# A change to a kernel

A Trainium2 kernel in raw Bass. Each change is traced through the code before it is run; then its result is given, and at the end why.

## The inputs

From the reference program:

~~~python
D_MODEL = 1024
BATCH = 1
SEQ = 1024
DEPTH = 2
PE_DIM = 256
HEAD_DIM = 64
ROPE_THETA = 10000.0
ATT_WIDTH = 3 * D_MODEL // 8
ATT_HEADS = ATT_WIDTH // HEAD_DIM
Q_RANK = D_MODEL // 4
IDX_HEADS = 8
IDX_DIM = 64
TOPK_MAX = 256
Q_BLOCK = 128
RWKV_WIDTH = 3 * D_MODEL // 8
RWKV_HEADS = RWKV_WIDTH // HEAD_DIM
DECAY_RANK = 64
ICLR_RANK = 64
GATE_RANK = 128
GN_EPS = 64e-5
POOL_WINDOWS = (2, 4, 8, 16)
POOL_WIDTH = D_MODEL - ATT_WIDTH - RWKV_WIDTH
POOL_GROUP = POOL_WIDTH // len(POOL_WINDOWS)
A_SIZES = (Q_RANK, HEAD_DIM, HEAD_DIM, IDX_DIM, IDX_HEADS)
B_SIZES = (RWKV_WIDTH, RWKV_WIDTH, RWKV_WIDTH, DECAY_RANK, ICLR_RANK, GATE_RANK)
A_COLS = sum(A_SIZES)
B_COLS = sum(B_SIZES)
N_IN = A_COLS + B_COLS + POOL_WIDTH
MIX_WIDTH = ATT_WIDTH + RWKV_WIDTH + POOL_WIDTH
D_FF = 4 * D_MODEL
ALPHA = (2 * DEPTH) ** 0.25
BETA = (8 * DEPTH) ** -0.25
LN_EPS = 1e-5
RMS_EPS = 1e-6
kernel_name = 'hymba_dsa_rwkv7_pool_deepnorm'
~~~

The reference program's inputs, by name, type and shape:

~~~text
x: float32 [1, 1024, 1024]
p: float32 [2, 1, 1024, 256]
positions: int32 [1, 1024]
ln_emb_g: float32 [1024]
ln_emb_b: float32 [1024]
w_in: float32 [2, 1024, 2120]
w_uq: float32 [2, 256, 384]
w_uqi: float32 [2, 256, 512]
attn_norm_g: float32 [2, 384]
rwkv_mu: float32 [2, 1408]
rwkv_w0: float32 [2, 384]
rwkv_w2: float32 [2, 64, 384]
rwkv_a0: float32 [2, 384]
rwkv_a2: float32 [2, 64, 384]
rwkv_g2: float32 [2, 128, 384]
rwkv_k_k: float32 [2, 384]
rwkv_k_a: float32 [2, 384]
rwkv_r_k: float32 [2, 6, 64]
rwkv_lnx_g: float32 [2, 384]
rwkv_lnx_b: float32 [2, 384]
pool_w: float32 [2, 4, 64, 64]
pool_scale: float32 [2, 256]
w_out: float32 [2, 1024, 1024]
ln1_g: float32 [2, 1024]
ln1_b: float32 [2, 1024]
mlp_w1: float32 [2, 1024, 4096]
mlp_w2: float32 [2, 4096, 1024]
pe_proj: float32 [2, 256, 1024]
pe_gate: float32 [2, 1024, 1024]
pe_gate_b: float32 [2, 1024]
ln2_g: float32 [2, 1024]
ln2_b: float32 [2, 1024]
~~~

## The kernel

This version passes the check below. Parts that the changes do not touch are left out, as marked.

~~~python
from contextlib import ExitStack
import numpy as np
import concourse.bass as bass
from concourse import mybir
F32 = mybir.dt.float32
F32R = mybir.dt.float32r
I32 = mybir.dt.int32
ALU = mybir.AluOpType
ACT = mybir.ActivationFunctionType
ds = bass.ds
P = 128
DM = 1024
S = 1024
DEPTH = 2
KT = DM // P
HALF = 512
# ... lines 17 to 27 left out
FB = 8
FT = DFF // FB // P
# ... lines 30 to 63 left out
GAP = 2
N_F = 2 * FT
N_WOUT, N_GATE, N_MLP = KT, KT + GAP, FB * N_F
W_LAYER = ZW + N_WOUT + N_GATE + N_MLP
MLP0 = ZW + N_WOUT + N_GATE
# ... lines 69 to 110 left out
    before, after = dict(zip(TOP_ORDER, [1] + TOP_ORDER)), dict(zip(TOP_ORDER, TOP_ORDER[1:]))
# ... lines 112 to 116 left out
        if after.get(b) in after:
# ... lines 118 to 142 left out
def trunk(nc, xT, pT, pos, w_in, w_uq, w_lr, w_pool, w_out, w_gate, w_pe, w_1, w_2, par, emb, con1, con2, out):
    cs_dram = nc.dram_tensor("cs_scratch", (2, P, S), F32, kind="Internal").ap()
    with ExitStack() as ctx:
        def sb(name, shape, scope=ctx, dt=F32):
            return scope.enter_context(nc.sbuf_tensor(name, shape, dt))
        def sem(name):
            return ctx.enter_context(nc.semaphore(name))
# ... lines 150 to 157 left out
        ident, block_ones, mean_ones, causal = cc("ident"), cc("block"), cc("mean"), cc("causal")
# ... lines 159 to 170 left out
        PZ = sb("PZ", [P, 2, S])
# ... lines 172 to 202 left out
        KA = sb("KA", [P, 3, S], m)
        LP = sb("LP", [P, 3, S], m)
# ... lines 205 to 213 left out
        KN = sb("KN", [P, 2, 3, NB // 2, 2], pre)
        pre.close()
        loop = ExitStack()
        PX = sb("PX", [P, 3, 2, CH + 1], loop)
        PI = sb("PI", [P, 3, P], loop)
        AR = sb("AR", [P, 3, 2, P], loop)
# ... lines 220 to 235 left out
        MT = sb("MT", [P, 3, P], loop)
# ... lines 237 to 245 left out
        Y = sb("Y", [P, KT, S], m)
        WH = sb("WH", [P, 2, KT, P], m, F32R)
        WL = sb("WL", [P, 2, KT, P], m, F32R)
        out_only = ExitStack()
        ML = sb("ML", [P, KT, S], out_only, F32R)
        out_only.close()
        SQ = sb("SQ", [P, 4, HALF], m)
        STD = sb("STD", [P, 2, HALF], m)
        RST = sb("RST", [P, 2, HALF], m)
        PE_IN = sb("PE_IN", [P, 2, S], m)
        PEW = sb("PEW", [P, KT, 2, P], m)
        RB = sb("RB", [P, 4, HALF], m)
        m.close()
        banks = [ctx.enter_context(nc.psum_tensor(f"bank{i}", [P, HALF], F32)) for i in range(4)]
        wide1 = ctx.enter_context(nc.psum_tensor("wide1", [P, 2 * HALF], F32))
        wide2 = ctx.enter_context(nc.psum_tensor("wide2", [P, 2 * HALF], F32))
        BK_ = [banks[0][:, :], banks[1][:, :], banks[2][:, :], banks[3][:, :], wide1[:, 0:HALF], wide1[:, HALF:],
               wide2[:, 0:HALF], wide2[:, HALF:]]
        WIDE = [wide1, wide2]
        NARROW = [BK_[2], BK_[3]]
        w_landed = [sem(f"w_landed{i}") for i in range(RING)]
        w_used = sem("w_used")
        tables_landed, uqi_landed, uq_landed = sem("tables_landed"), sem("uqi_landed"), sem("uq_landed")
        par_landed, dup_landed, rwkv_landed, pe_landed = (
            sem(n) for n in ("par_landed", "dup_landed", "rwkv_landed", "pe_landed"))
        x_landed = [sem(f"x_landed{i}") for i in range(2)]
        pos_landed, con_landed, cs_stored, out_stored = (
            sem(n) for n in ("pos_landed", "con_landed", "cs_stored", "out_stored"))
        met = sem("met")
        passed = sem("passed")
        MEETS = 4
# ... lines 277 to 283 stand in the diff
        wide_uses, narrow_uses, turned_uses = ([], []), [], []
        for kind, b, h in plan:
            if kind in ("lg", "s", "pt"):
                wide_uses[h % 2].append((kind, b, h))
            elif kind == "rms":
                for c in range(3):
                    wide_uses[c % 2].append(("o", c))
            elif kind in ("iq", "q"):
                turned_uses.append((kind, b))
            elif kind == "vt" or (kind == "pv" and h == 0):
                narrow_uses.append((kind, b))
        zbank = [Bank(sem(f"z_full{i}"), sem(f"z_free{i}"), [i for i in range(ZW) if i != KIKSW])
                 for i in range(2)]
        wide = [Bank(sem(f"wide_full{i}"), sem(f"wide_free{i}"), wide_uses[i]) for i in range(2)]
        narrow = Bank(sem("narrow_full"), sem("narrow_free"), narrow_uses, [("pv", b) for b in range(NB)])
        turned = Bank(sem("turned_full"), sem("turned_free"), turned_uses)
        swapped = {"kik": sem("kik_swapped"), "iq": sem("iq_swapped"), "q": sem("q_swapped")}
        rotated = {"iq": sem("iq_rotated"), "q": sem("q_rotated")}
        nth_rotation = {use: [u for u in turned_uses if u[0] == use[0]].index(use) for use in turned_uses}
        n_rotations = {kind: sum(u[0] == kind for u in turned_uses) for kind in ("iq", "q")}
        def rotations(L, use):
            return L * n_rotations[use[0]] + nth_rotation[use]
        def swap_halves(e, dst, src, done):
            for lo in range(0, P, HD):
                for to, frm in ((lo, lo + HD // 2), (lo + HD // 2, lo)):
                    e.dma_start(dst[to:to + HD // 2], src[frm:frm + HD // 2]).then_inc(done, 16)
        kik_done, relu_used, scores_ready, topk_done, bias_ready = (
            sem(n) for n in ("kik_done", "relu_used", "scores_ready", "topk_done", "bias_ready"))
        max_ready, probs_ready, pv_done, sumsq_ready, rms_std, rms_done = (
            sem(n) for n in ("max_ready", "probs_ready", "pv_done", "sumsq_ready", "rms_std", "rms_done"))
        weights_ready, weighted = sem("weights_ready"), sem("weighted")
# ... lines 315 to 322 left out
        prep = [Bank(sem(f"prep_full{i}"), sem(f"prep_free{i}"), prep_uses[i]) for i in range(4)]
        prep_no = {u: n % 2 for n, u in enumerate(prep_seq)}
        tanh_done, key_sq, key_norm = (sem(n) for n in ("tanh_done", "key_sq", "key_norm"))
# ... lines 326 to 336 left out
        rb = [Bank(sem(f"rw_full{i}"), sem(f"rw_free{i}"), loop_uses[i]) for i in range(8)]
        px_ones, exps_ready, v_staged, r_copied, tilde_ready, masked, decay_used, seeds_ready = (
            sem(n) for n in ("px_ones", "exps_ready", "v_staged", "r_copied", "tilde_ready", "masked", "decay_used",
# ... lines 340 to 356 left out
        post_full, post_vector, post_scalar = (sem(n) for n in ("post_full", "post_vector", "post_scalar"))
        y_rstd = sem("y_rstd")
        y_sq, y_scaled, y_affine, bonus_in, bonus_half = (
            sem(n) for n in ("y_sq", "y_scaled", "y_affine", "bonus_in", "bonus_half"))
# ... lines 361 to 367 left out
        N_DENSE = FT + KT
        D_USES = (N_WOUT + KT + FB * N_DENSE) // 2
        d_full = [sem(f"d_full{i}") for i in range(4)]
        d_free = [sem(f"d_free{i}") for i in range(4)]
        pe_full = [sem(f"pe_full{i}") for i in range(4)]
        pe_free = [sem(f"pe_free{i}") for i in range(4)]
        gate_ready, relu_h, square_ready, high_ready, low_ready, w_high = (
            sem(n) for n in ("gate_ready", "relu_h", "square_ready", "high_ready", "low_ready", "w_high"))
        w_low, high_x, low_x = sem("w_low"), sem("high_x"), sem("low_x")
        m_high, m_low = sem("m_high"), sem("m_low")
        N_SPLIT = N_WOUT + KT + FB * N_F
        def split_seq(i):
            return i - ZW - (GAP if i >= MLP0 else 0)
        def last_tile(i):
# ... lines 382 to 384 left out
            return N_WOUT + KT + (j if j < FT else FT + 2 * (j - FT) + 1)
        mixed = [A3[:, i, :] for i in range(3)] + [BZ[:, BR + i, :] for i in range(3)] + [PZ[:, i, :] for i in range(2)]
        block = ctx.enter_context(nc.Block())
        def hs(hf):
            return slice(hf * HALF, (hf + 1) * HALF)
# ... lines 390 to 402 left out
        def _(e):
# ... lines 404 to 406 left out
            for hf in range(2):
                e.dma_start(Y[:, :, hs(hf)], xT[:, :, hs(hf)]).then_inc(x_landed[hf], 16)
            def weight_block(L, i):
# ... lines 410 to 412 left out
                elif i < ZW + N_WOUT:
                    src = w_out[ds(L, 1), i - ZW]
                else:
                    src = w_gate[ds(L, 1), i - ZW - N_WOUT]
                e.dma_start(WR[:, i % RING, :, :], src[0]).then_inc(w_landed[i % RING], 16)
            with e.Fori(0, DEPTH) as L:
# ... lines 419 to 427 left out
                for hf in range(2):
                    e.wait_ge(kik_done, L * 2 + (hf + 1))
                    e.dma_start(A3[HD:P, 2, hs(hf)], A3[0:HD, 2, hs(hf)]).then_inc(dup_landed, 16)
                    e.dma_start(IK2[0:HD, hs(hf)], IK2[HD:P, hs(hf)]).then_inc(dup_landed, 16)
                    if hf == 0:
                        weight_block(L, 4)
                        weight_block(L, 5)
                for i in range(6, ZW + RING):
                    weight_block(L, i)
                e.wait_ge(met, met_value(L, 0))
                for c in range(2):
                    blocks = con2[chunk(c), 0:(6 + LEVELS) * P].rearrange("p (k w) -> p k w", w=P)
                    e.dma_start(C2P[chunk(c), 0:6 + LEVELS, :], blocks[:, :, chunk(c)]).then_inc(rwkv_landed, 16)
                e.dma_start(i64, con2[:, NC2 - CH:NC2]).then_inc(rwkv_landed, 16)
                e.dma_start(LG[:, :, :], w_lr[ds(L, 1)][0, :, 2]).then_inc(rwkv_landed, 16)
                e.dma_start(LWA[:, :, :, :], w_lr[ds(L, 1)][0, :, 0:2]).then_inc(rwkv_landed, 16)
                e.dma_start(PW[:, :, :], w_pool[ds(L, 1)][0]).then_inc(rwkv_landed, 16)
                e.wait_ge(met, met_value(L, 2))
                settle(e)
                for i in range(ZW + RING, MLP0 - GAP):
                    weight_block(L, i)
                    if i == ZW + N_WOUT + 1:
                        e.wait_ge(d_full[3], L * D_USES + N_WOUT // 2)
                        settle(e)
                        e.dma_start(PE_IN[:, :, :], pT[ds(L, 1)][0]).then_inc(pe_landed, 16)
                        e.dma_start(PEW[:, :, :, :], w_pe[ds(L, 1)][0]).then_inc(pe_landed, 16)
                with e.Fori(0, FB) as f:
                    for i in range(N_F):
                        e.wait_ge(w_used, L * W_LAYER + f * N_F + (MLP0 + i + 1))
                        src = w_1 if i < FT else w_2
                        e.dma_start(WR[:, i % RING, :, :], src[ds(L * FB + f, 1), i % FT][0])\
                         .then_inc(w_landed[i % RING], 16)
            e.wait_ge(ln_out, 16 * (1 + 2 * DEPTH))
            e.dma_start(out, X[:, :, :]).then_inc(out_stored, 16)
# ... lines 462 to 473 stand in the diff
                        e.wait_ge((ln_sq, ln_sq_later)[hf], u * KT + (kt + 1))
                        e.matmul(BK_[6 + hf], mean_ones, SQ[:, 2 * hf + kt % 2, :], start=kt == 0, stop=kt == KT - 1)\
                         .then_inc(ln_sqf, 1)
            e.sem_inc(w_used, RING)
            for b in zbank + wide + [narrow, turned] + prep + rb:
                e.sem_inc(b.free, 1)
            for s in d_free + pe_free:
                e.sem_inc(s, 1)
            e.wait_ge(con_landed, 32)
            layer_norm(0, x_landed)
            e.drain().then_inc(met, 1)
            def ring_wait(L, i):
                e.wait_ge(w_landed[i % RING], L * landed_per_layer(i % RING) + landed_before(i))
            def z_half(L, i, hf):
                if hf == 0:
                    ring_wait(L, i)
                    if i == 0:
                        ring_wait(L, RING - 1)
                e.wait_ge(zbank[hf].free, zbank[hf].before(L, i))
                for kt in range(KT):
                    if i == 0:
                        e.wait_ge(ln_out, L * 32 + (hf * KT + kt + 1))
                    mm = e.matmul(BK_[hf], WR[:, i % RING, kt, :], X[:, kt, hs(hf)], start=kt == 0, stop=kt == KT - 1)
                mm.then_inc((zbank[0].full, w_used)[hf], 1 + (i == KIK and hf == 1))
            def from_cq(L, use, blk, n):
                b = use[1]
                e.wait_ge(turned.free, turned.before(L, use))
                for i in range(n):
                    for kt in range(2):
                        mm = e.matmul(NARROW[1][:, i * P:(i + 1) * P], UQ[:, blk + i, kt, :],
# ... lines 504 to 731 left out
            with e.Fori(0, DEPTH) as L:
# ... lines 733 to 767 left out
                for what, i in prep_seq:
# ... lines 769 to 772 left out
                    for hf in range(2):
                        b = prep[2 * n + hf]
                        e.wait_ge(b.free, b.before(L, (what, i)))
                        if what in "wa":
                            mm = e.matmul(BK_[2 * n + hf], LWA[:, "wa".index(what), i, :], BZ[:, BW, hs(hf)],
# ... lines 778 to 784 left out
                        else:
                            mm = e.matmul(BK_[2 * n + hf], PW[:, i, :], PZ[:, i, hs(hf)], start=True, stop=True)
# ... lines 787 to 796 left out
                for n, (what, i) in enumerate(post_seq):
                    for hf in range(2):
                        if n >= 4:
                            post_read(e, L, post_seq[n - 4], hf)
                        if what == "var":
                            e.wait_ge(y_sq, L * 6 + (2 * (NP - 1) + hf + 1))
                            mm = head_sums(post_bank((what, i), hf), G1, hf)
                        elif what == "spread":
                            e.wait_ge(y_rstd, L + 1)
                            mm = head_spread(post_bank((what, i), hf), G2, i, hf)
                        else:
                            if what == "bonus":
                                e.wait_ge(bonus_in, L * 3 + (i + 1))
                            w, x = {"mean": (block_ones, LP[:, i, hs(hf)]), "bonus": (block_ones, G3[:, i, hs(hf)]),
                                    "gate": (LG[:, i, :], BZ[:, BG, hs(hf)])}[what]
                            mm = e.matmul(post_bank((what, i), hf), w, x, start=True, stop=True)
                        mm.then_inc(post_full, 1)
                meet(e, L, 2)
                def dense(n, i, ws, high, low, kts=KT, f=0, ready=None, halves=(0, 1)):
                    e.wait_ge(w_low, L * N_SPLIT + f * N_F + (split_seq(i) + 1))
                    s = split_seq(i) % 2
                    for hf in halves:
                        b = 2 * (n % 2) + hf
                        e.wait_ge(d_free[b], L * D_USES + f * (N_DENSE // 2) + (n // 2 + 1))
                        for kt in range(kts):
                            if ready:
                                ready(kt, hf)
                            w, q = ws(kt), hs(hf)
                            e.matmul(BK_[b], WH[:, s, w, :], high[:, kt, q], start=kt == 0, stop=False)
                            e.matmul(BK_[b], WH[:, s, w, :], low[:, kt, q], start=False, stop=False)
                            mm = e.matmul(BK_[b], WL[:, s, w, :], high[:, kt, q], start=False, stop=kt == kts - 1)
                        mm.then_inc(d_full[b], 1)
                for mt in range(KT):
# ... lines 830 to 838 stand in the diff
                    if mt < 2:
                        e.wait_ge(ln_std, (L * 2 + 2) * 2)
                    e.wait_ge(pe_free[b], L * 4 + (mt // 2 + 1))
                    for kt in range(2):
                        mm = e.matmul(BK_[4 + b], PEW[:, mt, kt, :], PE_IN[:, kt, hs(hf)], start=kt == 0, stop=kt == 1)
                    mm.then_inc(pe_full[b], 1)
                    dense(N_WOUT + mt, ZW + N_WOUT + mt, lambda kt: kt, XH, XL, halves=(hf,),
                          ready=(lambda kt, hf: e.wait_ge(low_x, L * 16 + (hf * KT + kt + 1))) if mt == 0 else None)
                with e.Fori(0, FB) as f:
                    for j in range(FT):
                        dense(N_WOUT + KT + j, MLP0 + j, lambda kt: kt, XH, XL, f=f)
                    for n in range(KT):
# ... lines 851 to 859 stand in the diff
            def layer_norm(u, gain=None, offset=None, dst=None, high=None, between=None):
                for kt in range(KT):
                    e.wait_ge(ln_xc, u * 16 + (kt + 1))
                    if kt >= 2:
                        e.wait_ge(ln_sqf, u * 16 + (kt - 1))
                    e.activation(SQ[:, kt % 2, :], Y[:, kt, hs(0)], ACT.Square).then_inc(ln_sq, 1)
                for hf in range(2):
                    e.wait_ge(ln_sqf, u * 16 + KT * (hf + 1))
                    e.activation(STD[:, hf, :], BK_[6 + hf], ACT.Sqrt, bias=LN_EPS).then_inc(ln_std, 1)
                if between:
                    between()
                for n in range(2 * KT):
                    hf, kt = n // KT, n % KT
                    if high is not None:
                        e.wait_ge(ln_out, u * 16 + (n + 1))
                        e.activation(high[:, kt, hs(hf)], Y[:, kt, hs(hf)], ACT.Copy).then_inc(high_x, 1)
                    else:
                        e.wait_ge(ln_xn, u * 16 + (n + 1))
                        e.activation(dst[:, kt, hs(hf)], Y[:, kt, hs(hf)], ACT.Identity, bias=offset(kt),
                                     scale=gain(kt)).then_inc(ln_out, 1)
            def tables():
                e.wait_ge(cs_ready, 1)
                for j in range(2):
                    e.activation(BZ[:, 4 + j, :], BZ[:, 7 - j, :], ACT.Sin, scale=cc("sgn", 1) if j else 1.0)\
                     .then_inc(cos_ready, 1)
                for j in range(2):
                    e.wait_ge(cos_ready, j + 1)
                    e.dma_start(cs_dram[j], BZ[:, 4 + j, :]).then_inc(cs_stored, 16)
            layer_norm(0, lambda kt: EMB[:, kt:kt + 1], lambda kt: EMB[:, KT + kt:KT + kt + 1], X, between=tables)
            e.wait_ge(cs_stored, 32)
# ... lines 890 to 910 left out
            def rwkv_tile(T, t, more):
# ... lines 912 to 945 left out
                for c in range(2):
                    e.wait_ge(rb[4 + c].full, rb[4 + c].written(T, f"Y{c}"))
# ... lines 948 to 950 left out
            with e.Fori(0, DEPTH) as L:
                for kind, b, h in plan:
                    if kind == "z":
# ... lines 954 to 967 left out
                        e.activation(dst[:, hs(h)], BK_[h], ACT.Copy).then_inc(zbank[h].free, 1)
                        if b == KIK:
                            e.wait_ge(zbank[h].free, zbank[h].read(L, KIK))
                            settle(e)
                            swap_halves(e, PB[:, 1, hs(h)], PB[:, 0, hs(h)], swapped["kik"])
# ... lines 973 to 1014 left out
                for i in range(NP):
                    for hf in range(2):
                        e.activation(T1[:, i, hs(hf)], BZ[:, BK + i, hs(hf)], ACT.Square, scale=par_col("kk", i))\
                         .then_inc(key_sq, 1)
                e.activation(BZ[0:HD, BW, :], BZ[0:HD, BW, :], ACT.Tanh).then_inc(tanh_done, 1)
                for what, i in prep_seq:
# ... lines 1021 to 1023 left out
                    for hf in range(2):
# ... lines 1025 to 1027 left out
                        if what == "w":
                            ins = e.activation(LP[:, i, hs(hf)], ps, ACT.Sigmoid, bias=par_col("w0", i))
                        elif what == "a":
                            ins = e.activation(KA[:, i, hs(hf)], ps, ACT.Sigmoid, bias=par_col("a0", i))
                        elif what == "n":
                            ins = e.activation(KN[:, hf, :, :, :].rearrange("p i t g -> p (i t g)"),
                                               ps[:, 0:3 * NB], ACT.Sqrt)
                        else:
                            ins = e.activation(PZ[:, i, hs(hf)], ps, ACT.Copy, scale=par_col("ps", i))
                        ins.then_inc(b.free, 1)
# ... lines 1038 to 1044 left out
                for i in range(NP):
                    for hf in range(2):
                        post_read(e, L, ("mean", i), hf)
                        e.activation(G1[:, i, hs(hf)], LP[:, i, hs(hf)], ACT.Square).then_inc(y_sq, 1)
# ... lines 1049 to 1060 left out
                def split_high(L, i, f=0):
                    e.wait_ge(w_landed[i % RING], L * landed_per_layer(i % RING) + f * (16 * N_F // RING)
                              + landed_before(i))
                    if i >= MLP0 + 2:
                        n = last_tile(i - 2)
                        e.wait_ge(d_full[2 * (n % 2) + 1], L * D_USES + f * (N_DENSE // 2) + (n // 2 + 1))
                    elif i >= MLP0:
                        n = N_WOUT + KT - 2 + (i - MLP0)
                        e.wait_ge(d_full[2 * (n % 2) + 1], L * D_USES + f * (N_DENSE // 2) + (n // 2 + 1))
                    elif i >= ZW + 2:
                        n = last_tile(i - 2)
                        e.wait_ge(d_full[2 * (n % 2) + 1], L * D_USES + (n // 2 + 1))
# ... lines 1073 to 1076 left out
                for i in range(ZW + 1, ZW + N_WOUT):
                    split_high(L, i)
                for i in range(2):
                    split_high(L, ZW + N_WOUT + i)
                layer_norm(L * 2 + 1, high=XH)
                for mt in range(KT):
                    if 0 < mt < KT - 1:
                        split_high(L, ZW + N_WOUT + mt + 1)
                    for hf in range(2):
                        b = 2 * (mt % 2) + hf
                        e.wait_ge(d_full[b], L * D_USES + ((N_WOUT + mt) // 2 + 1))
                        e.activation(RB[:, b, :], BK_[b], ACT.Sigmoid, bias=par_col("gb", mt)).then_inc(gate_ready, 1)
                with e.Fori(0, FB) as f:
                    split_high(L, MLP0, f)
                    for j in range(FT):
                        split_high(L, MLP0 + j + 1, f)
                        n = N_WOUT + KT + j
                        for hf in range(2):
                            b = 2 * (n % 2) + hf
                            e.wait_ge(d_full[b], L * D_USES + f * (N_DENSE // 2) + (n // 2 + 1))
                            e.activation(RB[:, b, :], BK_[b], ACT.Relu).then_inc(relu_h, 1)
                        for hf in range(2):
                            b = 2 * (n % 2) + hf
                            e.wait_ge(square_ready, L * (2 * FT * FB) + f * (2 * FT) + (2 * j + hf + 1))
                            e.activation(HH[:, j, hs(hf)], RB[:, b, :], ACT.Copy).then_inc(high_ready, 1)
                    for j in range(FT + 1, N_F):
                        split_high(L, MLP0 + j, f)
                layer_norm(L * 2 + 2, lambda kt: par_col("l2g", kt), lambda kt: par_col("l2b", kt), X)
                meet(e, L, 3)
        @block.gpsimd
        def _(e):
            def layer_norm(u):
                for kt in range(KT):
                    e.wait_ge(ln_xc, u * 16 + (KT + kt + 1))
                    if kt >= 2:
                        e.wait_ge(ln_sqf, u * 16 + (KT + kt - 1))
                    if not isinstance(u, int):
                        settle(e)
                    y = Y[:, kt, hs(1)]
                    e.tensor_tensor(SQ[:, 2 + kt % 2, :], y, y, ALU.mult).then_inc(ln_sq_later, 1)
            layer_norm(0)
            meet(e, 0, -1)
            def shift(tile, mu, part):
# ... lines 1120 to 1124 left out
                elif part == 2:
                    e.tensor_tensor(tile[:, HALF:S], tile[:, HALF:S], d, ALU.add)
# ... lines 1127 to 1129 left out
                else:
                    e.tensor_tensor(tile[:, 0:HALF], tile[:, 0:HALF], d, ALU.add)
                e.drain()
            def scores(L, b, h):
# ... lines 1134 to 1136 left out
                e.tensor_tensor(SC[:, sl, 0:n], SC[:, sl, 0:n], R[:, w, 0:n], ALU.add).then_inc(relu_used, 1)
                e.drain()
                if h == IH - 1:
                    e.tensor_tensor(SC[:, sl, b * P:n], SC[:, sl, b * P:n], causal, ALU.add).then_inc(scores_ready, 1)
            def pool(j, part):
                z, n = PZ[:, j, :], POOL_HALO + HALF
                for hf in (1 - part,):
                    src, dst = SHT[:, 0, :], SHT[:, 1, :]
                    if hf == 1:
                        e.tensor_tensor(dst[:, 1:n], z[:, S - n + 1:S], z[:, S - n:S - 1], ALU.add)
                    else:
                        e.memset(dst[:, 0:POOL_HALO], 0.0)
                        e.tensor_copy(dst[:, POOL_HALO:POOL_HALO + 1], z[:, 0:1])
                        e.tensor_tensor(dst[:, POOL_HALO + 1:n], z[:, 1:HALF], z[:, 0:HALF - 1], ALU.add)
                    e.drain()
                    valid = 1
                    for step in (2,) if j == 0 else (2, 4, 8):
                        src, dst, valid = dst, src, valid + step
                        e.tensor_tensor(dst[:, valid:n], src[:, valid:n], src[:, valid - step:n - step], ALU.add)
                        e.drain()
                    first = 0
                    for lo, win in ((0, src), (HD, dst)):
# ... lines 1159 to 1166 left out
                        e.tensor_tensor(z[q, hs(hf)], win[q, POOL_HALO:n], z[q, hs(hf)], ALU.subtract)
                        e.drain()
            def tilde(T, t):
# ... lines 1170 to 1173 left out
                for k, src, px in ((0, KK[:, :, sl], slice(0, CH)), (1, BZ[:, BR:BR + 3, sl], slice(1, CH + 1))):
                    for p in range(NP):
                        ins = e.tensor_tensor(chunks(AR[:, p, k, :]), chunks(src[:, p, :]), PX[:, p, :, px], ALU.mult)
                    ins.then_inc(tilde_ready, 1)
# ... lines 1178 to 1180 left out
                for dst, src in ((BH, BT), (KH, KTL)):
                    for p in range(NP):
                        ins = e.tensor_tensor(chunks(dst[:, p, :]), chunks(src[:, p, :]),
                                              PX[:, p, :, CH:CH + 1].broadcast_to([P, 2, CH]), ALU.mult)
                    ins.then_inc(tilde_ready, 1)
            def rwkv_tile(T, t, more):
                am = AM[:, :, 0, :]
                for lo, hi, banks in ((0, 4, ((0, "hE"), (1, "hO"))), (4, 6, ((2, "aE"), (3, "aO")))):
# ... lines 1189 to 1196 left out
                    e.tensor_tensor(TT[:, hh, :], TT[:, hh, :], spread(i64, hi - lo), ALU.add)\
# ... lines 1198 to 1205 left out
            with e.Fori(0, DEPTH) as L:
# ... lines 1207 to 1246 left out
                for i in range(ZW, MLP0 - GAP):
                    split_low(i)
                    if i == ZW + N_WOUT + 1:
                        layer_norm(L * 2 + 1)
                with e.Fori(0, FB) as f:
                    for i in range(N_F):
                        split_low(MLP0 + i, f)
                layer_norm(L * 2 + 2)
                meet(e, L, 3)
        @block.vector
        def _(e):
            def layer_norm(u, between=None, affine=None, high_before=0):
                for hf in range(2):
                    e.wait_ge(ln_mu, u * 2 + (hf + 1))
                    for kt in range(KT):
                        e.tensor_tensor(Y[:, kt, hs(hf)], Y[:, kt, hs(hf)], BK_[4 + hf], ALU.subtract)\
                         .then_inc(ln_xc, 1)
                if between:
                    between()
                for hf in range(2):
                    q = hs(hf)
                    e.wait_ge(ln_std, u * 2 + (hf + 1))
                    e.reciprocal(RST[:, hf, :], STD[:, hf, :])
                    e.drain()
                    if not affine:
                        for kt in range(KT):
                            e.tensor_tensor(Y[:, kt, q], Y[:, kt, q], RST[:, hf, :], ALU.mult).then_inc(ln_xn, 1)
                    else:
                        for n in range(KT + 3):
                            if n < KT:
                                e.tensor_tensor(Y[:, n, q], Y[:, n, q], RST[:, hf, :], ALU.mult).then_inc(ln_xn, 1)
                            if 1 <= n <= KT:
                                gain, offset = affine(n - 1)
                                e.tensor_scalar(Y[:, n - 1, q], Y[:, n - 1, q], gain, offset, ALU.mult, ALU.add)\
                                 .then_inc(ln_out, 1)
                            if n >= 3:
                                kt = n - 3
                                e.wait_ge(high_x, high_before + (hf * KT + kt + 1))
# ... lines 1285 to 1290 stand in the diff
            e.drain()
            e.tensor_scalar(BZ[:, 1, :], BZ[:, 1, :], cc("invf", 1), None, ALU.mult)
            e.drain()
            def reduced_angle(j, quarter):
                e.tensor_scalar(BZ[:, 2, :], BZ[:, 1, :], 1 / TWO_PI, quarter, ALU.mult, ALU.add)
                e.drain()
                e.tensor_scalar(BZ[:, 2, :], BZ[:, 2, :], MAGIC, None, ALU.add)
                e.drain()
                e.tensor_scalar(BZ[:, 2, :], BZ[:, 2, :], MAGIC, None, ALU.subtract)
                e.drain()
                e.scalar_tensor_tensor(BZ[:, 3, :], BZ[:, 2, :], -C1F, BZ[:, 1, :], ALU.mult, ALU.add)
                e.drain()
                e.scalar_tensor_tensor(BZ[:, 3, :], BZ[:, 2, :], -C2F, BZ[:, 3, :], ALU.mult, ALU.add)
                e.drain()
                e.scalar_tensor_tensor(BZ[:, j, :], BZ[:, 2, :], -C3F, BZ[:, 3, :], ALU.mult, ALU.add)
                e.drain()
                if quarter:
                    e.tensor_scalar(BZ[:, j, :], BZ[:, j, :], float(np.pi / 2), None, ALU.add)
                    e.drain()
                e.tensor_scalar(BZ[:, j, :], BZ[:, j, :], PI_SAFE, -PI_SAFE, ALU.min, ALU.max)
                e.drain()
            def last_angle():
                reduced_angle(7, 0.25)
                e.drain().then_inc(cs_ready, 1)
            reduced_angle(6, 0.0)
            for hf in range(2):
                e.wait_ge(x_landed[hf], 16)
            layer_norm(0, last_angle)
            meet(e, 0, -1)
            def rotate(L, use, dst, n):
                kind, b = use
# ... lines 1322 to 1327 left out
                e.tensor_tensor(dst[:, :, :], dst[:, :, :], QZS[:, k, 0:n, :], ALU.add).then_inc(rotated[kind], 1)
# ... lines 1329 to 1342 left out
            def maximum(L, b, h):
# ... lines 1344 to 1349 left out
                e.tensor_tensor_reduce(out=PB[:, w, 0:n], in0=WIDE[w][:, 0:n], in1=bias, scale=1.0,
                                       scalar=-3e38, op0=ALU.add, op1=ALU.max, accum_out=MX[:, b, h:h + 1])\
# ... lines 1352 to 1355 left out
            def finish_attention(L, b):
# ... lines 1357 to 1363 left out
                e.tensor_tensor_reduce(out=T2[:, 0:3, :].rearrange("p a t -> p (a t)"), in0=o, in1=o, scale=1.0,
                                       scalar=0.0, op0=ALU.mult, op1=ALU.add, accum_out=SS[:, b:b + 1])
# ... lines 1366 to 1375 left out
            def mask_seeds(T, g):
# ... lines 1377 to 1381 left out
                e.tensor_tensor(TI[:, g::2, :], TI[:, g::2, :], spread(i64, 3), ALU.add).then_inc(rb[2 + g].free, 1)
            def rwkv_tile(T, more):
                for c in range(2):
                    ins = e.tensor_tensor(MT[:, :, chunk(c)], spread(i64, 3),
                                          PX[:, :, c, CH:CH + 1].broadcast_to([P, 3, CH]), ALU.mult)
                ins.then_inc(decay_used, 1)
                for i in lv:
                    for g in range(2):
                        full(T, g, ("XE", "XO")[g] + str(i))
                        e.tensor_tensor(XS[:, g::2, :], heads3(g, 0), spread(i64, 3), ALU.add).then_inc(rb[g].free, 1)
                for c in range(2):
                    full(T, 6 + c, f"M{c}")
                    e.tensor_tensor(MT[:, :, chunk(c)], heads3(6 + c, 0), MT[:, :, chunk(c)], ALU.add)\
# ... lines 1395 to 1397 left out
                for c in range(2):
                    full(T, 4 + c, f"G{c}")
                    e.tensor_tensor(GT[:, :, chunk(c)], heads3(4 + c, 0), GT[:, :, chunk(c)], ALU.add)\
# ... lines 1401 to 1409 left out
            with e.Fori(0, DEPTH) as L:
                e.wait_ge(tables_landed, L * 32 + 32)
                for kind, b, h in plan:
                    if kind == "z" and b == KIK:
                        q = hs(h)
# ... lines 1415 to 1419 left out
                        e.tensor_tensor(A3[0:HD, 2, q], PB[0:HD, 0, q], PB[0:HD, 1, q], ALU.add)
                        e.tensor_tensor(IK2[HD:P, q], PB[HD:P, 0, q], PB[HD:P, 1, q], ALU.add)
# ... lines 1422 to 1467 left out
                for i in range(NP):
                    n = prep_no[("e", i)]
                    for hf in range(2):
                        e.wait_ge(prep[2 * n + hf].full, prep[2 * n + hf].written(L, ("e", i)))
                        e.scalar_tensor_tensor(KK[:, i, hs(hf)], BZ[:, BK + i, hs(hf)], par_col("kk", i),
# ... lines 1473 to 1479 left out
                    e.scalar_tensor_tensor(BZ[:, BK + i, :], T4[:, :], 1.0, BZ[:, BK + i, :], ALU.add, ALU.mult)
                    e.drain()
                for i in range(NP):
# ... lines 1483 to 1485 left out
                    e.tensor_tensor_scan(LP[:, i, :], RSM[:, :], LP[:, i, :], 0.0, ALU.mult, ALU.add)
# ... lines 1487 to 1494 left out
                def centre(i):
                    for hf in range(2):
                        post_written(e, L, ("mean", i), hf)
                        e.scalar_tensor_tensor(LP[:, i, hs(hf)], post_bank(("mean", i), hf), -1.0 / HD,
                                               LP[:, i, hs(hf)], ALU.mult, ALU.add).then_inc(post_vector, 1)
                def bonus(i):
                    for hf in range(2):
                        post_written(e, L, ("bonus", i), hf)
                        e.tensor_tensor(G4[:, i, hs(hf)], post_bank(("bonus", i), hf), BZ[:, BV + i, hs(hf)],
                                        ALU.mult).then_inc(post_vector, 1)
                def normalise(i):
                    for hf in range(2):
                        post_written(e, L, ("spread", i), hf)
                        e.tensor_tensor(LP[:, i, hs(hf)], LP[:, i, hs(hf)], post_bank(("spread", i), hf), ALU.mult)\
                         .then_inc(post_vector, 1)
                    e.drain().then_inc(y_scaled, 1)
                def gated(i):
                    e.wait_ge(y_affine, L * 3 + (i + 1))
                    e.tensor_tensor(LP[:, i, :], LP[:, i, :], G4[:, i, :], ALU.add)
                    e.drain()
                    for hf in range(2):
                        post_written(e, L, ("gate", i), hf)
                        e.tensor_tensor(BZ[:, BR + i, hs(hf)], post_bank(("gate", i), hf), LP[:, i, hs(hf)], ALU.mult)\
                         .then_inc(post_vector, 1)
                for i in range(NP):
                    centre(i)
                for i in range(NP):
                    bonus(i)
                for hf in range(2):
                    post_read(e, L, ("var", 0), hf)
                g2 = G2[:, :, :, :, :].rearrange("p f i t g -> p (f i t g)")
                e.reciprocal(g2, g2).then_inc(y_rstd, 1)
                normalise(0)
                normalise(1)
                gated(0)
                normalise(2)
                gated(1)
                gated(2)
                meet(e, L, 2)
                for kt in range(KT):
                    e.wait_ge(m_high, L * KT + (kt + 1))
                    e.tensor_tensor(ML[:, kt, :], mixed[kt], MH[:, kt, :].bitcast(F32), ALU.subtract)\
                     .then_inc(m_low, 1)
                for mt in range(KT):
                    for hf in range(2):
                        b = 2 * (mt % 2) + hf
# ... lines 1541 to 1546 stand in the diff
                        b = 2 * (mt % 2) + hf
                        e.wait_ge(pe_full[b], L * 4 + (mt // 2 + 1))
                        e.wait_ge(gate_ready, L * 16 + (2 * mt + hf + 1))
                        e.tensor_tensor(RST[:, hf, :], RB[:, b, :], BK_[4 + b], ALU.mult).then_inc(pe_free[b], 1)
                        e.drain()
                        e.scalar_tensor_tensor(Y[:, mt, hs(hf)], Y[:, mt, hs(hf)], ALPHA, RST[:, hf, :],
                                               ALU.mult, ALU.add).then_inc(d_free[b], 1)
                with e.Fori(0, FB) as f:
                    for j in range(FT):
                        n = N_WOUT + KT + j
                        for hf in range(2):
                            b = 2 * (n % 2) + hf
                            e.wait_ge(relu_h, L * (2 * FT * FB) + f * (2 * FT) + (2 * j + hf + 1))
                            e.tensor_tensor(RB[:, b, :], RB[:, b, :], RB[:, b, :], ALU.mult).then_inc(square_ready, 1)
                        for hf in range(2):
                            b = 2 * (n % 2) + hf
                            e.wait_ge(high_ready, L * (2 * FT * FB) + f * (2 * FT) + (2 * j + hf + 1))
                            e.tensor_tensor(HL[:, j, hs(hf)], RB[:, b, :], HH[:, j, hs(hf)].bitcast(F32),
                                            ALU.subtract).then_inc(low_ready, 1)
                            e.drain().then_inc(d_free[b], 1)
                    for i in range(KT):
                        n = N_WOUT + KT + FT + i
                        for hf in range(2):
# ... lines 1570 to 1575 stand in the diff
    i = np.arange(P)
    f = np.float32
    c1 = np.zeros((P, NC1), f)
    c1[:, CC["ident"]:CC["ident"] + P] = np.eye(P)
    c1[:, CC["block"]:CC["block"] + P] = i[:, None] // HD == i[None] // HD
    c1[:, CC["mean"]:CC["mean"] + P] = 1.0 / DM
    c1[:, CC["causal"]:CC["causal"] + P] = np.where(i[None] <= i[:, None], 0.0, BIG)
    c1[:, CC["invf"]] = f(10000.0) ** (-np.arange(0, HD, 2, dtype=f) / f(HD))[i % 32]
    c1[:, CC["sgn"]] = np.where(i % HD < HD // 2, -1.0, 1.0)
    for j in range(2):
        win = np.where(i < HD, (2, 8)[j], (4, 16)[j])
        c1[:, CC["invc"] + 16 * j:CC["invc"] + 16 * (j + 1)] = 1.0 / np.minimum(np.arange(16)[None] + 1, win[:, None])
        c1[:, CC["invw"] + j] = 1.0 / win
    same = i[:, None] // CH == i[None] // CH
    before, upto = same & (i[:, None] < i[None]), same & (i[:, None] <= i[None])
    c2 = np.zeros((P, NC2), f)
    c2[:, 0:4 * P] = np.concatenate([before, upto, before, upto], 1)
    def merge(s):
        return (i[:, None] // (2 * s) == i[None] // (2 * s)) & (i[:, None] // s % 2 == 1) & (i[None] // s % 2 == 0)
    c2[:, 4 * P:5 * P], c2[:, 5 * P:6 * P] = merge(1), merge(1).T
    for n in range(1, LEVELS + 1):
        c2[:, (5 + n) * P:(6 + n) * P] = merge(2 ** n).T
    c2[:, NC2 - CH:] = i[:, None] % CH == np.arange(CH)[None]
    return c1, c2
def kernel(**inputs):
    import numpy as _np
    import concourse.bacc as _bacc
    from concourse import mybir as _mybir
    from concourse.bass_utils import run_bass_kernel_spmd as _run
    a = {k: _np.asarray(v) for k, v in inputs.items()}
    def blocks(w, kt, cols):
        L, _, M = w.shape
# ... lines 1608 to 1634 left out
    w1 = w1.reshape(DEPTH * FB, FT, P, KT, P)
    w2 = blocks(a["mlp_w2"].reshape(DEPTH * FB, FT * P, DM), FT, P)
    w2 = w2.reshape(DEPTH * FB, FT, 2, P, FT, P).transpose(0, 1, 3, 2, 4, 5).reshape(DEPTH * FB, FT, P, KT, P)
# ... lines 1638 to 1651 left out
    ins, args = {}, []
    for name, v in arrays.items():
        v = _np.ascontiguousarray(v)
        ins[f"in_{name}"] = v
        args.append(nc.dram_tensor(f"in_{name}", v.shape, _mybir.dt.from_np(v.dtype), kind="ExternalInput").ap())
    args.append(nc.dram_tensor("out_T", (P, KT, S), F32, kind="ExternalOutput").ap())
    trunk(nc, *args)
    r = _run(nc, [ins], core_ids=[0])
    o = r.results[0]["out_T"]
    return _np.ascontiguousarray(o.transpose(1, 0, 2).reshape(DM, S).T)[None]
~~~

## The check

Each version is built for the chip and then run in the instruction-level simulator with its race detector on. The run must end, and the outputs must be finite and agree with the reference within bounds. A version can fail by a data race, a semaphore race, a deadlock, NaN or inf, wrong values, a read of memory that it has not written, or a refusal by the build. The simulator fills memory that was never written with NaN and refuses most reads of bytes that still belong to an earlier tile.

## Change 1, to the kernel above

~~~diff
--- before.py
+++ after.py
@@ -277,7 +277,8 @@
         def met_value(L, n):
             return L * (4 * MEETS) + 4 * (n + 2)
         cos_ready, cs_ready = sem("cos_ready"), sem("cs_ready")
-        ln_sq_later = sem("ln_sq_later")
+        ln_sq_later, ln_sum = sem("ln_sq_later"), sem("ln_sum")
+        LN_SUMS = 2 + 2 * FB
         ln_mu, ln_xc, ln_sq, ln_sqf, ln_var, ln_std, ln_xn, ln_out = (
             sem(n) for n in ("ln_mu", "ln_xc", "ln_sq", "ln_sqf", "ln_var", "ln_std", "ln_xn", "ln_out"))
         plan = mix_plan()
@@ -462,12 +463,15 @@
             e.wait_ge(out_stored, 16)
         @block.tensor
         def _(e):
-            def layer_norm(u, landed=None):
+            def layer_norm(u, landed=None, sums=None):
                 for hf in range(2):
                     if landed:
                         e.wait_ge(landed[hf], 16)
-                    for kt in range(KT):
-                        mm = e.matmul(BK_[4 + hf], mean_ones, Y[:, kt, hs(hf)], start=kt == 0, stop=kt == KT - 1)
+                        for kt in range(KT):
+                            mm = e.matmul(BK_[4 + hf], mean_ones, Y[:, kt, hs(hf)], start=kt == 0, stop=kt == KT - 1)
+                    else:
+                        e.wait_ge(ln_sum, sums + (hf + 1))
+                        mm = e.matmul(BK_[4 + hf], mean_ones, RST[:, hf, :], start=True, stop=True)
                     mm.then_inc(ln_mu, 1)
                 for hf in range(2):
                     for kt in range(KT):
@@ -830,9 +834,7 @@
                     dense(mt, ZW + mt, lambda kt: kt, MH, ML,
                           ready=(lambda kt, hf: e.wait_ge(m_low, L * KT + (kt + 1)) if hf == 0 else None)
                           if mt == 0 else None)
-                for b in range(4):
-                    e.wait_ge(d_free[b], L * D_USES + (N_WOUT // 2 + 1))
-                layer_norm(L * 2 + 1)
+                layer_norm(L * 2 + 1, sums=L * LN_SUMS)
                 e.wait_ge(pe_landed, L * 32 + 32)
                 for mt, hf in [(0, 0), (1, 0), (0, 1), (1, 1)] + [(mt, hf) for mt in range(2, KT) for hf in range(2)]:
                     b = 2 * (mt % 2) + hf
@@ -851,9 +853,7 @@
                         dense(N_WOUT + KT + FT + n, MLP0 + FT + n // 2, lambda kt: n % 2 * FT + kt, HH, HL, FT, f,
                               (lambda kt, hf: e.wait_ge(low_ready, L * (2 * FT * FB) + f * (2 * FT) + (2 * kt + hf + 1)))
                               if n == 0 else None)
-                for b in range(4):
-                    e.wait_ge(d_free[b], L * D_USES + (D_USES + 1))
-                layer_norm(L * 2 + 2)
+                layer_norm(L * 2 + 2, sums=L * LN_SUMS + 2 * FB)
                 e.drain().then_inc(met, 1)
         @block.scalar
         def _(e):
@@ -1285,6 +1285,14 @@
                                 e.tensor_tensor(XL[:, kt, q], Y[:, kt, q], XH[:, kt, q].bitcast(F32), ALU.subtract)\
                                  .then_inc(low_x, 1)
                             e.drain()
+            def add_to_sum(kt, hf):
+                if kt == 0:
+                    return
+                e.drain()
+                q = hs(hf)
+                ins = e.tensor_tensor(RST[:, hf, :], Y[:, 0, q] if kt == 1 else RST[:, hf, :], Y[:, kt, q], ALU.add)
+                if kt == KT - 1:
+                    ins.then_inc(ln_sum, 1)
             e.wait_ge(con_landed, 32)
             e.wait_ge(pos_landed, 16)
             e.tensor_copy(BZ[:, 1, :], BZ[:, 0, :].bitcast(I32))
@@ -1541,6 +1549,7 @@
                         e.wait_ge(d_full[b], L * D_USES + (mt // 2 + 1))
                         e.scalar_tensor_tensor(Y[:, mt, hs(hf)], X[:, mt, hs(hf)], ALPHA, BK_[b], ALU.mult, ALU.add)\
                          .then_inc(d_free[b], 1)
+                        add_to_sum(mt, hf)
                 layer_norm(L * 2 + 1, affine=lambda kt: (par_col("l1g", kt), par_col("l1b", kt)), high_before=L * 16)
                 for mt in range(KT):
                     for hf in range(2):
@@ -1570,6 +1579,7 @@
                             b = 2 * (n % 2) + hf
                             e.wait_ge(d_full[b], L * D_USES + f * (N_DENSE // 2) + (n // 2 + 1))
                             e.tensor_tensor(Y[:, i, hs(hf)], Y[:, i, hs(hf)], BK_[b], ALU.add).then_inc(d_free[b], 1)
+                            add_to_sum(i, hf)
                 layer_norm(L * 2 + 2)
                 meet(e, L, 3)
 def constants():
~~~

### Trace

1. The diff, in order.
- Hunk 1 adds semaphore `ln_sum` and `LN_SUMS = 2 + 2 * FB`, which is 18 with `FB = 8`.
- Hunk 2 changes the tensor engine's `layer_norm`. With `landed` it keeps the eight matmuls over `Y`. Otherwise it waits on `ln_sum` and issues one matmul of `mean_ones` with `RST[:, hf, :]` into `BK_[4 + hf]`.
- Hunk 3 removes four `d_free` waits before `layer_norm(L * 2 + 1)` and passes `sums=L * LN_SUMS`.
- Hunk 4 removes four `d_free` waits before `layer_norm(L * 2 + 2)` and passes `sums=L * LN_SUMS + 2 * FB`.
- Hunk 5 adds `add_to_sum(kt, hf)` on the vector engine. It drains, adds `Y` tiles into `RST[:, hf, :]`, and increments `ln_sum` at `kt == 7`.
- Hunk 6 calls it in the output-projection loop over `mt`.
- Hunk 7 calls it in the second MLP loop over `i`, inside `Fori(0, FB)`.

2. Semaphore count. The output projection gives two increments per layer (mt=7, hf 0 and 1). The MLP gives two per f, so 16 over f=0..7. The total is 18, equal to `LN_SUMS`.
- Layer 0, u=1: waits for 1 and 2. These are the increments at mt=7.
- Layer 0, u=2: `sums` is 16, so it waits for 17 and 18. Before f=7 the count is 2+14=16, so 17 is f=7, hf=0 and 18 is f=7, hf=1.
- Layer 1: 19 and 20, then 35 and 36.
All increments come from the vector engine, in its order. The count closes.

3. Is the sum right within one pass? At kt=0 the helper returns. At kt=1 it writes `Y[:, 0, q] + Y[:, 1, q]`, so nothing stale in `RST` is read. At kt=2..7 it adds `Y[:, kt, q]`, and the leading `e.drain()` covers both the preceding `Y` write and the previous `RST` write. In the MLP, each f starts afresh at i=1, and only f=7 is used. `mean_ones` carries 1/DM, so one matmul of the eight-tile sum yields the mean. The arithmetic closes.

4. Is the new matmul operand legal? `RST` is made by `sb("RST", [P, 2, HALF], m)`, hence F32 in SBUF. The moving slice is 128 by 512 and the output is one 2 KiB bank, with `start=True, stop=True`. This agrees with the Trainium skill's TensorE page, which limits the moving operand to 512 columns. Legal.

5. The removed `d_free` waits ordered the PE's reads of `Y` after the vector's writes. The `ln_sum` increment at kt=7 is on the last `RST` add itself, issued after a drain that follows the `Y` write, so it carries the needed order for its half. Later `dense` calls still wait on `d_free[b]` themselves. Closed.

6. Is `RST` free for the whole `mt` loop? Formerly, in this phase, it was first written in the vector's `layer_norm`, by `e.reciprocal(RST[:, hf, :], STD[:, hf, :])`, after `ln_mu` and `ln_std`. Now its first write is at mt=1. The allocation lines decide who else holds those bytes:
`ML = sb("ML", [P, KT, S], out_only, F32R)`
`out_only.close()`
`SQ = sb("SQ", [P, 4, HALF], m)`
`STD = sb("STD", [P, 2, HALF], m)`
`RST = sb("RST", [P, 2, HALF], m)`
`ML` is released before `SQ` is allocated, so the tiles after it reuse its space. Per partition, counted from the start of `ML`:
- `ML`: 8 * 1024 * 4 = 32768 bytes, offsets 0 to 32767, 4096 bytes per kt.
- `SQ`: 4 * 512 * 4 = 8192, offsets 0 to 8191.
- `STD`: 4096, offsets 8192 to 12287.
- `RST`: 4096, offsets 12288 to 16383.
- `PE_IN`: 8192, from 16384. `PEW`: 8192, from 24576. `RB` begins at 32768.
So `RST[:, 0, :]` is `ML[:, 3, 0:512]` and `RST[:, 1, :]` is `ML[:, 3, 512:1024]`.
The sync engine's guard agrees: `e.wait_ge(d_full[3], L * D_USES + N_WOUT // 2)` holds the `PE_IN` and `PEW` loads until the last output-projection matmul has finished.

7. Is `ML` still read while the helper writes? The tensor engine runs `dense(mt, ZW + mt, lambda kt: kt, MH, ML, ...)` for mt=0..7, and every call has, for kt=0..7 and both halves,
`e.matmul(BK_[b], WH[:, s, w, :], low[:, kt, q], start=False, stop=False)`
with `low` being `ML`. So `ML[:, 3, :]` is read in each of the eight calls.
The vector's first trips are:
- mt=0: waits `d_full[0]` then `d_full[1]` at 1, writes `Y[:, 0, :]`; `add_to_sum` returns.
- mt=1, hf=0: b=2, waits `d_full[2] >= 1`, writes `Y[:, 1, 0:512]`, drains, then writes `RST[:, 0, :]`, which is `ML[:, 3, 0:512]`.
At that moment the PE has finished only mt=1, hf=0. Still to come are mt=2..7, each reading `ML[:, 3, 0:512]` at kt=3, hf=0.

8. Could some wait order those reads against the write? For mt=2 the PE waits `d_free[0] >= 2`. With the initial increment of 1, the second comes from the vector's mt=0, hf=0, before the write. Its other wait, `w_low`, concerns the weight split and not the vector's sum. So `dense(2)` at hf=0 may read before, during or after the write at mt=1. The vector's own wait, `d_full[2]`, covers only a completed earlier tile.
For mt=3, hf=0, `d_free[2]` is released by the vector's Y instruction at mt=1, issued just before the drain and the `RST` write; that increment does not cover the later write either. Nothing orders the pair. The half hf=1 repeats this with `d_full[3]` and `ML[:, 3, 512:1024]`.

9. Consequence besides the race: from mt=3 on, PE reads that come after the write take sums of `Y` in place of the low part of the mixed input, so values would also drift. The unordered pair exists on every schedule, in layer 0, and is met before any output.

10. Remaining places. The MLP's use of `RST` comes after `out_only`'s data is dead; the gate loop's last use of `RST` is on the same engine, with drains between it and the MLP's first `RST` write. Where `HH` and `HL` are allocated is left out, so nothing is claimed of overlap there. The PE's read of `RST` in `layer_norm` precedes the vector's reciprocal through `ln_mu`, which the vector awaits before `ln_std`. Closed. No wait lacks its increment, so a deadlock is not indicated.

11. Weighing: counts, arithmetic and operand rules hold. The certain fault is the vector's write of `RST` at mt=1, hf=0 against the PE's reads of `ML[:, 3, :]` for mt=2 and later, on shared bytes and with no semaphore between. Wrong values come second, behind the race. The forecast is that the race detector stops the version in layer 0's output projection.

Verdict before the run: it fails with a data race (chance of passing: 4 in 100).

### Result

The version failed with a data race.

~~~text
RaceCondition: Single-core race (core 0)
READ(ML) without proper synchronization with prior op WRITE(RST) which is DVE instruction #948, but this READ is only synchronized with DVE instructions through #945.
Prior Instruction I-10573 : DVE TensorTensor out=[dt.float32@RST_set:[[1024, 128], [1, 512]]] in=[dt.float32@Y_set:[[8192, 128], [1, 512]], dt.float32@Y_set+1024:[[8192, 128], [1, 512]]] op=AluOpType.add 
Current Instruction I-4063 :  PE Matmult out=[dt.float32@bank0_set:[[512, 128], [1, 512]]] in=[dt.float32r@ML_set+3072:[[8192, 128], [1, 512]], dt.float32r@WH_set+384:[[2048, 128], [1, 128]]] start_tensor_calc=False stop_tensor_calc=False tile_size=(128, 128) tile_position=(0, 0) 
~~~

## Trying a fix

Steps 6 to 8 found this fault. The message's WRITE(RST), DVE #948, is the `add_to_sum(1, 0)` add; READ(ML) at offset 3072 is `ML[:, 3, 0:512]`, and the PE is synchronized only through #945. The running sum needs bytes outside `ML`: `RB` starts at 32768 and is idle until the gate.

~~~diff
--- before.py
+++ after.py
@@ -464,5 +464,5 @@
         @block.tensor
         def _(e):
-            def layer_norm(u, landed=None, sums=None):
+            def layer_norm(u, landed=None, sums=None, total=RST):
                 for hf in range(2):
                     if landed:
@@ -472,5 +472,5 @@
                     else:
                         e.wait_ge(ln_sum, sums + (hf + 1))
-                        mm = e.matmul(BK_[4 + hf], mean_ones, RST[:, hf, :], start=True, stop=True)
+                        mm = e.matmul(BK_[4 + hf], mean_ones, total[:, hf, :], start=True, stop=True)
                     mm.then_inc(ln_mu, 1)
                 for hf in range(2):
@@ -835,5 +835,5 @@
                           ready=(lambda kt, hf: e.wait_ge(m_low, L * KT + (kt + 1)) if hf == 0 else None)
                           if mt == 0 else None)
-                layer_norm(L * 2 + 1, sums=L * LN_SUMS)
+                layer_norm(L * 2 + 1, sums=L * LN_SUMS, total=RB)
                 e.wait_ge(pe_landed, L * 32 + 32)
                 for mt, hf in [(0, 0), (1, 0), (0, 1), (1, 1)] + [(mt, hf) for mt in range(2, KT) for hf in range(2)]:
@@ -1286,10 +1286,10 @@
                                  .then_inc(low_x, 1)
                             e.drain()
-            def add_to_sum(kt, hf):
+            def add_to_sum(kt, hf, total=RST):
                 if kt == 0:
                     return
                 e.drain()
                 q = hs(hf)
-                ins = e.tensor_tensor(RST[:, hf, :], Y[:, 0, q] if kt == 1 else RST[:, hf, :], Y[:, kt, q], ALU.add)
+                ins = e.tensor_tensor(total[:, hf, :], Y[:, 0, q] if kt == 1 else total[:, hf, :], Y[:, kt, q], ALU.add)
                 if kt == KT - 1:
                     ins.then_inc(ln_sum, 1)
@@ -1550,5 +1550,5 @@
                         e.scalar_tensor_tensor(Y[:, mt, hs(hf)], X[:, mt, hs(hf)], ALPHA, BK_[b], ALU.mult, ALU.add)\
                          .then_inc(d_free[b], 1)
-                        add_to_sum(mt, hf)
+                        add_to_sum(mt, hf, RB)
                 layer_norm(L * 2 + 1, affine=lambda kt: (par_col("l1g", kt), par_col("l1b", kt)), high_before=L * 16)
                 for mt in range(KT):
~~~

The first sum now goes to `RB[:, 0:2, :]`, clear of `ML`, and `ln_sum` orders the PE's read after it. The scalar engine overwrites `RB` only after `d_full` of a gate tile, which the PE issues after the mean matmuls. The MLP keeps `RST`, since `RB` is busy there and `ML` is dead. Counts and space are unchanged. The remaining risk is a left-out user of the bytes under `RB`, or a second hidden fault. Chance of passing: 88 in 100.

The patched version passed the check.

The pass confirms that the output projection's sum is safe in `RB[:, 0:2, :]` and that keeping `RST` in the MLP is too; it was not run on a chip. The patch cures the fault: it adds no wait, keeps the one-matmul mean in both norms, and gives up no overlap that the printed lines show. No other printed place needs the same mend. Left-out users of the bytes under `RB` are excluded only as far as the simulator checks.

## Why change 1 failed

A write and a read of the same bytes on two engines need an order between them, whatever the tiles are called; here every PE read of `ML` needs the old bytes, so the write must come after it. The rule is the race detector's, on bytes that the allocation lines make shared.

In the passing kernel this phase first wrote `RST` at `e.reciprocal(RST[:, hf, :], STD[:, hf, :])`, after `ln_mu` and `ln_std`, hence after every projection matmul.

The trace in hindsight. The forecast was right; steps 6 and 8, which hold, decided it.

Step 7 is false in "the PE has finished only mt=1, hf=0": mt=0 is finished too, and mt=1, hf=1 and mt=2, hf=0 may be, since `d_free[0]` was released at mt=0. Its "Still to come are mt=2..7" therefore need not hold either.

Step 9 is too narrow in "from mt=3 on": a mt=2 read may already follow the write, as step 8 says, and hf=0 reads are certain to follow it only from mt=4.

Step 11 is false in "for mt=2 and later" with "no semaphore between": from mt=4 on, the `d_free[0]` wait needs the vector's mt=2 work and so orders the reads after the mt=1, hf=0 write. Of the hf=0 reads, those of mt=2 and mt=3 race with that write. The vector's later adds into `RST` race with later reads in the same way.

The wrong values that it puts second have the same cause, and the patched version lacks them. The pass also settles the `ln_sum` count of step 2 in the simulator. Where `HH` and `HL` lie was rightly left open.

To carry over. When a change writes a scratch tile earlier than before, lay out in bytes any tile whose stack was closed before that scratch was allocated, and check that its last accesses, reads and writes alike and DMAs included, are ordered before the new first write.
